# A change to a kernel

A Trainium2 kernel in Tile. Each change is traced through the code before it is run; then its result is given, and at the end why.

## The inputs

From the reference program:

~~~python
D_MODEL = 2048
BATCH = 1
SEQ = 256
DEPTH = 1
D_MIX = D_MODEL
MLSTM_WIDTH = D_MIX // 2
MLSTM_HEADS = 4
MLSTM_HEAD_DIM = MLSTM_WIDTH // MLSTM_HEADS
MLSTM_CHUNK = 128
CONV_WIDTH = 4
S5_WIDTH = D_MIX - MLSTM_WIDTH
S5_GROUP = 16
S5_GROUPS = S5_WIDTH // S5_GROUP
S5_STATE = 64
S5_DT_MIN = 1e-3
S5_DT_MAX = 1e-1
PEER_HEADS = 8
PEER_NKEYS = 128
PEER_EXPERTS = PEER_NKEYS * PEER_NKEYS
PEER_TOPK = 16
PEER_QDIM = 256
PEER_BLOCK = 128
RMS_EPS = 1e-6
N_IN = 4 * MLSTM_WIDTH + 2 * MLSTM_HEADS + S5_WIDTH
HEAD_DIM = 128
SB_HEADS = 6
SB_BLOCK = 128
DIL_GROUPS = ((128, 1), (512, 4), (2048, 16))
DIL_HEADS_PER_GROUP = 2
DIL_HEADS = DIL_HEADS_PER_GROUP * len(DIL_GROUPS)
GLA_HEADS = 4
GLA_DK = 128
GLA_DV = 256
GLA_GATE_RANK = 16
GLA_GATE_TAU = 16.0
GLA_CHUNK = 64
N_BRANCH = 3
D_FF = -(-8 * D_MODEL // (3 * 256)) * 256
N_MOD = 6
EPS = 1e-6
SB_W = SB_HEADS * HEAD_DIM
DIL_W = DIL_HEADS * HEAD_DIM
DIL_OUT_W = DIL_HEADS_PER_GROUP * HEAD_DIM
def setup_inputs(seed=0):
    out = dict(first_inputs(seed))
    for name, value in second_inputs(seed + 1).items():
        if name != "x":
            out[name + "_2"] = value
    return out
def setup_inputs(seed=0):
    import zlib
    import numpy as np
    out = dict(_drawn_inputs(seed))
    spreads = {}
    factors = {'s5_lambda_re': 47.088,
     'norm1_gain_2': 8.0,
     'norm2_gain_2': 8.0,
     'sb_q_gain_2': 34.215,
     'sb_k_gain_2': 30.419,
     'dil_q_gain_2': 8.0,
     'dil_k_gain_2': 8.0,
     'b_gla_a_2': 8.0,
     'gla_out_gain_2': 8.0}
    for name, (base, spread) in spreads.items():
        noise = np.random.default_rng([zlib.crc32(name.encode()), seed]).standard_normal(out[name].shape)
        drawn = base * np.exp(spread * noise) if base else spread * noise
        out[name] = __import__('jax').numpy.asarray(drawn.astype(out[name].dtype))
    for name, factor in factors.items():
        out[name] = (out[name] * factor).astype(out[name].dtype)
    return out
~~~

## The kernel

This version passes the check below. Parts that the changes do not touch are left out, as marked.

~~~python
import math
from contextlib import ExitStack, contextmanager
import numpy as np
import concourse.bass as bass
import concourse.bacc as bacc
import concourse.tile as tile
from concourse import mybir
from concourse.bass_utils import run_bass_kernel_spmd
F32 = mybir.dt.float32
F32R = mybir.dt.float32r
BF16 = mybir.dt.bfloat16
I32 = mybir.dt.int32
# ... lines 13 to 15 left out
OP = mybir.AluOpType
# ... lines 17 to 19 left out
D = 2048
T = 256
# ... lines 22 to 30 left out
ADA = 80, 160
# ... lines 32 to 64 left out
        return z.reshape(128, -1)
    dt = np.broadcast_to(a["s5_log_dt"][0][:, None], (64, 64))
    o["s5p"] = np.concatenate([gp(a["s5_lambda_re"][0]), gp(a["s5_lambda_im"][0]), gp(dt),
                               gp(a["s5_b_re"][0]), gp(a["s5_b_im"][0]),
                               gp(a["s5_c_re"][0].transpose(0, 2, 1)), gp(a["s5_c_im"][0].transpose(0, 2, 1))], axis=1)
    o["s5d"] = rows(a["s5_d"][0].reshape(2, 4, 8, 16).transpose(1, 0, 2, 3))
    glu = a["s5_glu_w"][0].reshape(8, 8, 16, 2, 16)
    bd = np.zeros((8, 16, 8, 2, 8, 16), glu.dtype)
    for g8 in range(8):
        bd[g8, :, :, :, g8, :] = glu[:, g8].transpose(1, 0, 2, 3)
    o["glu"] = bd.reshape(128, 8 * 2 * 128)
    o["w_out"] = pack(a["w_out"][0], [512] * 4)
    o["wq"] = pack(a["peer_wq"][0], [512] * 4)
    o["subk"] = a["peer_subkeys"][0].transpose(2, 0, 1).reshape(128, 256)
    o["peer_u"] = pack(a["peer_u"][0].T, [512] * 32)
    o["peer_v"] = a["peer_v"][0]
    o["fg_row"] = rows(a["final_g"])
    o["c"] = a["c_2"]
    o["w_ada"] = a["w_ada_2"][0].T
    w = a["w_in_2"][0]
    cut = np.cumsum([768] * 6 + [512, 512, 1024, 1024, 16])
    sq, sk, sv, dq, dk, dv, gq, gk, gv, gr, ga, gates = np.split(w, cut, axis=1)
    o["w_in_2"] = pack(np.concatenate([ga, gq, gk, gv, sq, sk, sv, dq, dk, dv, gr], axis=1), W2_TILES)
    gates = gates.reshape(D, 3, 4, 512)
    o["w_gates"] = pack(np.concatenate([gates[:, b, n] for n in range(4) for b in range(3)], axis=1), [512] * 12)
    o["w_br"] = np.concatenate([pack(a[f"w_br_{b}_2"][0], [512] * 4) for b in ("sb", "dil", "gla")])
    o["w_out_2"] = pack(a["w_out_2"][0], [512] * 4)
    wf = a["w_ffn_in_2"][0].reshape(D, 2, 22, 256).transpose(0, 2, 1, 3).reshape(D, -1)
    o["w_ffn_in"] = pack(wf, [512] * 22)
    o["w_ffn_out"] = pack(a["w_ffn_out_2"][0], [512] * 4)
    hg = [cols(a[f"{n}_2"][0]) for n in ("sb_q_gain", "sb_k_gain", "dil_q_gain", "dil_k_gain", "gla_out_gain")]
    o["vecs2"] = np.concatenate([cols(a["norm1_gain_2"][0]), cols(a["norm2_gain_2"][0]), cols(a["b_ada_2"][0])] + hg,
                                axis=1)
    o["w_gla_a"] = a["w_gla_a_2"][0]
    o["b_gla_a"] = rows(a["b_gla_a_2"][0])
    return {k: np.ascontiguousarray(v) for k, v in o.items()}
def later(f):
    yield from f()
class Kern:
    def __init__(self, tc, A, ctx):
        self.tc, self.nc, self.A, self.ctx = tc, tc.nc, A, ctx
        self.side = [[], [], []]
        self.GB, self.heads = {}, set()
    def pool(self, name, bufs=1, space=None):
        return self.ctx.enter_context(self.tc.tile_pool(name=name, bufs=bufs, space=space) if space is not None
                                      else self.tc.tile_pool(name=name, bufs=bufs))
    def dump(self, name, ap):
        if name in self.A:
            self.nc.sync.dma_start(self.A[name], ap)
    def add_side(self, gen, q=0):
        self.side[q].append(gen)
    def step(self, n=1):
        for q in self.side:
            for _ in range(n):
                while q:
                    try:
                        next(q[0])
# ... lines 122 to 129 stand in the diff
        self.c = c = self.pool("const")
        self.act = self.pool("act")
        self.psG = self.pool("psg", 4, PSUM)
        self.psS = self.pool("pss", 4, PSUM)
        self.dram = self.pool("dram", 1, DRAM)
        jp = c.tile([128, 128], I32, name="jp")
        nc.gpsimd.iota(jp, pattern=[[1, 128]], base=0, channel_multiplier=-1)
        self.ident = c.tile([128, 128], F32, name="ident")
        nc.vector.tensor_scalar(self.ident, jp, 0.0, None, op0=OP.is_equal)
        self.tri = c.tile([128, 128], F32, name="tri")
        nc.vector.tensor_scalar(self.tri, jp, 0.0, None, op0=OP.is_ge)
        self.ones = c.tile([128, 128], F32, name="ones")
        nc.vector.memset(self.ones, 1.0)
        self.jp = jp
        self.iota = c.tile([128, 128], F32, name="iota")
        nc.gpsimd.iota(self.iota, pattern=[[1, 128]], base=0, channel_multiplier=0,
                       allow_small_or_imprecise_dtypes=True)
        self.macc = c.tile([128, 192], F32, name="macc")
        self.vecs = c.tile([128, 8 * 16], F32, name="vecs")
    def bank(self):
        return self.psS.tile([128, 512], F32, name="b")
    @contextmanager
    def stream(self, raws, sc, splits):
        old = getattr(self, "st", None), getattr(self, "stp", None)
        with self.tc.tile_pool(name="stream", bufs=1) as st:
            self.st, self.stp = st, (raws, sc, splits)
            yield
        self.st, self.stp = old
    def raw(self, src, n):
        r = self.st.tile([128, RC], F32, name="raw", bufs=self.stp[0])
        self.nc.sync.dma_start(r[:, :n], src)
        return r
    def split(self, r, n):
        nc = self.nc
        _, sc, bufs = self.stp
        h = self.st.tile([128, sc], F32R, name="wh", bufs=bufs)
        l = self.st.tile([128, sc], F32R, name="wl", bufs=bufs)
        nc.scalar.activation(h[:, :n], r, AF.Copy)
        nc.vector.tensor_tensor(l[:, :n], r, h[:, :n].bitcast(F32), op=OP.subtract)
        return h, l
    def gemm(self, wname, widths, KT, xh, xl, cb, steps=1, base=0, ks=None):
        nc, w = self.nc, self.A[wname]
        off = base
        ka, kb = ks or (0, KT)
        sc = self.stp[1]
        for i, wn in enumerate(widths):
            P = [self.psG.tile([128, 512], F32, name="g") for _ in range(2)]
            per = RC // wn
            sub = max(1, sc // wn)
            for k0 in range(ka, kb, per):
                kn = min(per, kb - k0)
                r = self.raw(bass.AP(tensor=w.tensor, offset=w.offset + off + 128 * k0 * wn,
                                     ap=[[kn * wn, 128], [1, kn * wn]]), kn * wn)
                for j0 in range(0, kn, sub):
                    jn = min(sub, kn - j0)
                    h, l = self.split(r[:, j0 * wn:(j0 + jn) * wn], jn * wn)
                    for j in range(jn):
# ... lines 187 to 202 left out
    def rsqrt(self, pool, v, name, bufs):
        V = self.nc.vector
# ... lines 205 to 208 left out
        for _ in range(3):
# ... lines 210 to 221 left out
    def load(self, p, src):
        ss = p.tile([128, 2, 4], F32, name="lss")
        X = []
# ... lines 225 to 237 left out
    def norm_T(self, X, r, xh, xl, work, gain, shift=None):
        nc, V = self.nc, self.nc.vector
        for q in range(4):
# ... lines 241 to 245 left out
            for k2 in range(2):
# ... lines 247 to 250 left out
                for i in range(2):
# ... lines 252 to 254 left out
                    if shift is None:
                        nc.scalar.activation(xh[:, k], pi, AF.Copy, scale=g)
                        V.scalar_tensor_tensor(xl[:, k], pi, g, xh[:, k].bitcast(F32), op0=OP.mult, op1=OP.subtract)
                    else:
                        nc.scalar.activation(v[:, i], pi, AF.Identity, scale=g, bias=shift[:, k:k + 1])
# ... lines 260 to 262 left out
    def s5_params(self, p):
# ... lines 264 to 269 left out
        def sm():
            n[0] += 1
            return p.tile([128, 32], F32, name=f"s5s{n[0]}")
        V = nc.vector
        dt, mag, th = sm(), sm(), sm()
        nc.scalar.activation(dt, ldt, AF.Exp)
        V.tensor_tensor(mag, lre, dt, op=OP.mult)
        V.tensor_tensor(th, lim, dt, op=OP.mult)
        nc.scalar.activation(mag, mag, AF.Exp)
        MAGIC = 12582912.0
        k = sm()
        V.tensor_scalar(k, th, 1.0 / (2 * math.pi), MAGIC, op0=OP.mult, op1=OP.add)
        V.tensor_scalar(k, k, MAGIC, None, op0=OP.subtract)
# ... lines 283 to 289 left out
        ab = sm()
# ... lines 291 to 295 left out
        sn, cs = sm(), sm()
        nc.scalar.activation(sn, th, AF.Sin)
        nc.scalar.activation(cs, ab, AF.Sin, scale=-1.0, bias=hp)
        V.tensor_tensor(ar, mag, cs, op=OP.mult)
        V.tensor_tensor(ai, mag, sn, op=OP.mult)
        den, t1, t2, fr, fi, am = sm(), sm(), sm(), sm(), sm(), sm()
        V.tensor_tensor(den, lre, lre, op=OP.mult)
        V.tensor_tensor(t1, lim, lim, op=OP.mult)
        V.tensor_tensor(den, den, t1, op=OP.add)
        V.reciprocal(den, den)
        V.tensor_scalar(am, ar, 1.0, None, op0=OP.subtract)
        yield
        V.tensor_tensor(t1, am, lre, op=OP.mult)
        V.tensor_tensor(t2, ai, lim, op=OP.mult)
        V.tensor_tensor(t1, t1, t2, op=OP.add)
        V.tensor_tensor(fr, t1, den, op=OP.mult)
        V.tensor_tensor(t1, ai, lre, op=OP.mult)
        V.tensor_tensor(t2, am, lim, op=OP.mult)
        V.tensor_tensor(t1, t1, t2, op=OP.subtract)
        V.tensor_tensor(fi, t1, den, op=OP.mult)
# ... lines 316 to 351 left out
        nc, V, q5 = self.nc, self.nc.vector, self.s5
# ... lines 353 to 408 left out
        nc, V = self.nc, self.nc.vector
# ... lines 410 to 432 left out
    def s5_states(self, p):
        E, Vt = self.nc.gpsimd, self.Vt
        S = self.S = p.tile([128, 32, 2, 32], F32, name="s5b")
        a8r, a8i = self.a8
        E.memset(S[:, 0], 0.0)
        for c in range(31):
            t1 = p.tile([128, 2, 32], F32, name="s5t1", bufs=2)
            t2 = p.tile([128, 2, 32], F32, name="s5t2", bufs=2)
            E.tensor_tensor(t1, a8r, S[:, c], op=OP.mult)
            E.tensor_tensor(t2, a8i, S[:, c, ::-1, :], op=OP.mult)
            E.tensor_tensor(t1, t1, Vt[:, c], op=OP.add)
            E.tensor_tensor(S[:, c + 1], t1, t2, op=OP.add)
            if c % 2:
                yield
        for _ in range(12):
            yield
    def s5_out(self, p, q, yg):
        nc, V, q5 = self.nc, self.nc.vector, self.s5
# ... lines 451 to 490 left out
    def s5_glu(self, p, yg, ys):
        nc, V = self.nc, self.nc.vector
# ... lines 493 to 500 left out
        for _ in range(20):
# ... lines 502 to 527 left out
    def mlstm_gates(self, p, gt):
        nc, V = self.nc, self.nc.vector
# ... lines 530 to 533 left out
        nc.scalar.activation(e, e, AF.Exp, scale=-1.0)
        nc.scalar.activation(e, e, AF.Ln, bias=1.0)
        V.tensor_scalar(lf, x, 0.0, None, op0=OP.min)
        V.tensor_tensor(lf, lf, e, op=OP.subtract)
# ... lines 538 to 555 left out
        V.tensor_scalar(mu, mu, 0.0, None, op0=OP.max)
# ... lines 557 to 560 left out
        nc.scalar.activation(w0, w0, AF.Exp)
        self.m0, self.w0 = m0, w0
        cm = p.tile([128, 128], F32, name="mg_cm")
        V.tensor_scalar(cm, self.jp, 0.0, NEG, op0=OP.is_gt, op1=OP.mult)
        self.cm = cm
        yield
    def mlstm_head(self, p, h, qT, kT, V1, hm):
        nc, V = self.nc, self.nc.vector
        for _ in range(2):
            yield
        hh = h % 2
        qh = [qT[:, 2 * hh + i] for i in range(2)]
        kh = [kT[:, 2 * hh + i] for i in range(2)]
# ... lines 574 to 577 left out
        for i in range(2):
            b = self.bank()
            nc.tensor.matmul(b[:, :257], kw[:, i * 128:(i + 1) * 128], V1[:, 0, hh], start=True, stop=True)
            nc.scalar.activation(C0[:, i], b[:, :257], AF.Copy)
        yield
        for c in range(2):
# ... lines 584 to 586 left out
            sm = p.tile([128, 8], F32, name="ml_sm", bufs=2)
            M, em, si, den, rc, ss = (sm[:, i:i + 1] for i in range(6))
            V.tensor_reduce(M, rm, axis=AX.X, op=OP.max)
            a = self.mg_a[:, 0, c * 4 + h:c * 4 + h + 1]
            if c:
                V.tensor_tensor(M, M, self.m0[:, h:h + 1], op=OP.max)
                V.tensor_tensor(si, self.m0[:, h:h + 1], M, op=OP.subtract)
                nc.scalar.activation(si, si, AF.Exp)
# ... lines 595 to 598 left out
            nc.scalar.activation(em, em, AF.Exp, scale=-1.0)
            V.tensor_scalar(M, M, -1.0, None, op0=OP.mult)
            nc.scalar.activation(rm, rm, AF.Exp, bias=M)
# ... lines 602 to 610 left out
            nc.tensor.matmul(b[:, :257], wt, V1[:, c, hh], start=True, stop=True)
            num = p.tile([128, 257], F32, name="ml_num", bufs=2)
            if c:
# ... lines 614 to 616 left out
                nc.scalar.activation(num, b2[:, :257], AF.Copy, scale=si)
# ... lines 618 to 632 left out
    def phase_a(self):
        nc, V, A = self.nc, self.nc.vector, self.A
        with ExitStack() as ex:
            xh = self.act.tile([128, KD, T], F32R, name="xh")
            xl = self.act.tile([128, KD, T], F32R, name="xl")
            with self.tc.tile_pool(name="pa0", bufs=1) as p0:
                nc.gpsimd.dma_start(self.vecs, A["vecs"])
                X, _, r = self.load(p0, A["x"])
# ... lines 641 to 648 left out
            self.add_side(self.s5_params(s5))
            self.add_side(later(lambda: self.s5_taps(s5, 0)))
# ... lines 651 to 663 left out
            self.add_side(self.s5_all(s5, uT, ys))
            self.add_side(self.mlstm_gates(mp, gt), 1)
# ... lines 666 to 669 left out
            def cb(i, P):
                half, kind = divmod(i, 4)
                if kind == 3:
# ... lines 673 to 675 left out
                    return self.add_side(fin(half, og), 1)
# ... lines 677 to 689 left out
                for n in range(4):
# ... lines 691 to 693 left out
                    nc.scalar.activation(y, zp[:, n, 0:T], AF.Copy, scale=cw(0))
# ... lines 695 to 698 left out
                if kind:
                    for h in range(2):
                        self.add_side(self.mlstm_head(mp, half * 2 + h, cur[1], cur[2], cur[0], hm), 1 + h)
            def fin(half, og):
                while not {2 * half, 2 * half + 1} <= self.heads:
# ... lines 704 to 709 left out
            while self.side[0]:
                self.step()
            X = [self.xx.tile([128, D], F32, name=f"X{tb}") for tb in range(2)]
# ... lines 713 to 720 left out
            def mix_hm():
                for q in range(2):
                    for tb in range(2):
# ... lines 724 to 726 left out
                        for n in range(4):
# ... lines 728 to 730 left out
                            nc.scalar.activation(mix_h[:, k, t], bn, AF.Copy, scale=g)
# ... lines 732 to 734 left out
            self.add_side(mix_hm(), 1)
# ... lines 736 to 739 left out
    def mixer_out(self, X, mix_h, mix_l):
        nc, V, A = self.nc, self.nc.vector, self.A
# ... lines 742 to 753 left out
        self.drain()
# ... lines 755 to 757 left out
    def ada(self, cr, j0, j1, every=1):
        nc = self.nc
        nc.gpsimd.dma_start(cr, bass.AP(tensor=self.A["c"].tensor, offset=self.A["c"].offset, ap=[[0, 128], [1, D]]))
        for _ in range(4):
            yield
        nc.scalar.activation(cr, cr, AF.Silu)
        for _ in range(6):
            yield
        w = self.A["w_ada"]
        for j in range(j0, j1):
# ... lines 768 to 771 left out
            for _ in range(every):
                yield
    def peer_scores(self, p, w, xh, xl):
        nc, V, A = self.nc, self.nc.vector, self.A
# ... lines 776 to 790 left out
        def cb(i, P):
            for tb in range(2):
# ... lines 793 to 803 left out
                self.add_side(tops(i, tb, sc))
        self.gemm("wq", [512] * 4, KD, xh, xl, cb)
    def peer_choose(self, w, off):
        nc, V = self.nc, self.nc.vector
        i1T, i2T, wT = self.i1T, self.i2T, self.wT
        for tb in range(2):
# ... lines 810 to 854 left out
            nc.scalar.activation(tv, tv, AF.Exp)
# ... lines 856 to 864 left out
    def peer_u(self, p, AT, xh, xl):
        nc, V = self.nc, self.nc.vector
# ... lines 867 to 882 left out
        self.drain()
    def peer_gates(self, AT):
        nc, V, E = self.nc, self.nc.vector, self.nc.gpsimd
# ... lines 886 to 888 left out
        for t0 in range(0, T, 4):
            b = self.bank()
            for n in range(2):
# ... lines 892 to 895 left out
                E.tensor_tensor(O2[:, n], O2[:, n], bc(self.wT), op=OP.mult)
# ... lines 897 to 912 left out
    def peer_v(self, p, AT, steps=1):
        nc, V = self.nc, self.nc.vector
# ... lines 915 to 940 left out
        self.drain()
        return P
    def peer(self, xh, xl):
        nc, V, A = self.nc, self.nc.vector, self.A
# ... lines 945 to 947 left out
        with self.tc.tile_pool(name="pu", bufs=1) as pu:
# ... lines 949 to 958 left out
            self.add_side(self.peer_choose(w, off))
            self.add_side(self.peer_gates(AT))
# ... lines 961 to 969 left out
            self.add_side(self.ada(z[:, 0], 0, ADA[0], 3), 1)
            P = self.peer_v(pu, AT, steps=1)
        def final_norm(p, p0):
            X = [p0.tile([128, D], F32, name="adac"), p.tile([128, D], F32, name="X1")]
# ... lines 974 to 1003 left out
        V = self.nc.vector
# ... lines 1005 to 1011 left out
        V = self.nc.vector
        m = self.mod(3 * i + 1)
        V.tensor_scalar(m, m, 1.0, None, op0=OP.add)
# ... lines 1015 to 1024 left out
    def masks(self, p):
        nc, V = self.nc, self.nc.vector
# ... lines 1027 to 1033 left out
        V.tensor_scalar(self.tris, jp, 0.0, None, op0=OP.is_lt)
# ... lines 1035 to 1042 left out
        for g, dil in enumerate((1, 4, 16)):
            m = p.tile([128, 384], F32, name="w0", bufs=2)
            V.tensor_scalar(m, df, 0.0, NEG, op0=OP.is_lt, op1=OP.mult)
            if 128 * dil < T:
                m2 = p.tile([128, 384], F32, name="w1", bufs=2)
                V.tensor_scalar(m2, df, 128.0 * dil, NEG, op0=OP.is_gt, op1=OP.mult)
                V.tensor_tensor(m, m, m2, op=OP.add)
            if dil > 1:
                mi = p.tile([128, 384], I32, name="w2", bufs=2)
                V.tensor_scalar(mi, di, dil - 1, None, op0=OP.bitwise_and)
                m2 = p.tile([128, 384], F32, name="w1", bufs=2)
                V.tensor_copy(m2, mi)
                V.tensor_scalar(m2, m2, 0.0, NEG, op0=OP.is_gt, op1=OP.mult)
                V.tensor_tensor(m, m, m2, op=OP.add)
            yield
            for hh in range(2):
                slope = 2.0 ** (-8.0 * (2 * g + hh + 1) / 6.0)
                b = p.tile([128, 384], F32, name=f"dbias{g}{hh}")
                V.scalar_tensor_tensor(b, df, -float(np.float32(slope)), m, op0=OP.mult, op1=OP.add)
                self.dbias.append(b)
            yield
        ii = p.tile([128, 128], I32, name="w0", bufs=2)
        nc.gpsimd.iota(ii, pattern=[[1, 128]], base=0, channel_multiplier=0)
        jj = p.tile([128, 128], I32, name="w1", bufs=2)
        nc.gpsimd.iota(jj, pattern=[[0, 128]], base=0, channel_multiplier=1)
        V.tensor_tensor(ii, ii, jj, op=OP.bitwise_xor)
        xf = p.tile([128, 128], F32, name="w2", bufs=2)
        V.tensor_copy(xf, ii)
        m2 = p.tile([128, 128], F32, name="w1", bufs=2)
        V.tensor_scalar(m2, jp, 0.0, 1000.0, op0=OP.is_lt, op1=OP.mult)
        V.tensor_tensor(xf, xf, m2, op=OP.add)
        self.glm = []
        glm = self.pb.tile([128, 7, 128], U8, name="t", bufs=3)
        for lv in range(-1, 6):
            m = glm[:, lv + 1]
            V.tensor_scalar(m, xf, float(2 ** (lv + 1)), None, op0=OP.is_lt)
            self.glm.append(m)
        V.tensor_copy(self.tri64, self.tri)
        V.memset(self.tri64[0:64, 64:128], 0.0)
        yield
    def headnorm(self, p, s, n):
        nc, V = self.nc, self.nc.vector
        sq = p.tile([128, 512], F32, name="hsq")
        nc.scalar.activation(sq[:, :n * 128], s, AF.Square)
        ss = p.tile([128, n], F32, name="hss", bufs=2)
        V.tensor_reduce(ss, sq[:, :n * 128].rearrange("p (h d) -> p h d", h=n), axis=AX.X, op=OP.add)
        r = self.rstd(p, ss, 128, "hrs")
        sv = s.rearrange("p (h d) -> p h d", h=n)
        V.tensor_tensor(sv, sv, r[:, :, None].to_broadcast([128, n, 128]), op=OP.mult)
    def sb_head(self, p, h):
        nc, V = self.nc, self.nc.vector
        q, k = self.sbqk[:, h], self.sbqk[:, 6 + h]
        b = self.bank()
        nc.tensor.matmul(b[:, 0:256], k[:, 0:128], q, start=True, stop=False, skip_group_check=True)
        nc.tensor.matmul(b[:, 256:384], k[:, 128:256], q[:, 128:256], start=False, stop=True, skip_group_check=True)
        z = p.tile([128, 384], F32, name="w0", bufs=2)
        e = p.tile([128, 384], F32, name="w1", bufs=2)
        lb = p.tile([128, 384], F32, name="w2", bufs=2)
        nc.scalar.activation(z, b[:, :384], AF.Copy, scale=128.0 ** -0.5)
# ... lines 1102 to 1108 stand in the diff
        b = self.bank()
# ... lines 1110 to 1116 stand in the diff
        v = self.vsb
        b = self.bank()
        vs = lambda tb: v[:, tb, h * 128:(h + 1) * 128]
        nc.tensor.matmul(b[:, 0:256], vs(0), lb[:, 0:256], start=True, stop=False, skip_group_check=True)
        nc.tensor.matmul(b[:, 128:256], vs(1), lb[:, 256:384], start=False, stop=True, skip_group_check=True)
        self.put_ob(h, slice(0, 256), b[:, 0:256])
        yield
    def put_ob(self, k, t, src, scale=None):
        nc, V = self.nc, self.nc.vector
        h, l = self.obh[:, k, t], self.obl[:, k, t]
        if scale is None:
            nc.scalar.activation(h, src, AF.Copy)
            V.tensor_tensor(l, src, h.bitcast(F32), op=OP.subtract)
        else:
            nc.scalar.activation(h, src, AF.Copy, scale=scale)
# ... lines 1132 to 1140 stand in the diff
            b = self.bank()
            nc.tensor.matmul(b[:, 0:128], q[:, 0:128], k[:, 0:128], start=True, stop=False, skip_group_check=True)
            nc.tensor.matmul(b[:, 128:384], q[:, 128:256], k, start=False, stop=True, skip_group_check=True)
            e = e3[g][:, 0]
            V.scalar_tensor_tensor(e, b[:, :384], 128.0 ** -0.5, self.dbias[hd], op0=OP.mult, op1=OP.add)
            m = p.tile([128, 2], F32, name="dmx", bufs=2)
            for tb, s in enumerate((slice(0, 128), slice(128, 384))):
                V.tensor_reduce(m[:, tb:tb + 1], e[:, s], axis=AX.X, op=OP.max)
            nm = p.tile([128, 2], F32, name="dnm", bufs=2)
            V.tensor_scalar(nm, m, -1.0, None, op0=OP.mult)
            for tb, s in enumerate((slice(0, 128), slice(128, 384))):
                nc.scalar.activation(e[:, s], e[:, s], AF.Exp, bias=nm[:, tb:tb + 1], accum_out=sm[:, g, tb:tb + 1])
            nc.scalar.activation(lse[:, g], sm[:, g], AF.Ln)
# ... lines 1154 to 1160 stand in the diff
        nc.scalar.activation(lse, lse, AF.Exp)
        V.tensor_tensor(m, lse[:, 0], lse[:, 1], op=OP.add)
        V.tensor_tensor(m, m, lse[:, 2], op=OP.add)
        V.tensor_tensor(sm, sm, m[:, None, :].to_broadcast([128, 3, 2]), op=OP.mult)
        V.reciprocal(sm, sm)
        V.tensor_tensor(sm, sm, lse, op=OP.mult)
        yield
        pts = []
        for g in range(3):
            e = E[g]
            for tb, s in enumerate((slice(0, 128), slice(128, 384))):
                V.tensor_scalar(e[:, s], e[:, s], sm[:, g, tb:tb + 1], None, op0=OP.mult)
            b = self.transpose4([e[:, i * 128:(i + 1) * 128] for i in range(3)])
            pt = e3[g][:, 1]
            nc.scalar.activation(pt, b[:, :384], AF.Copy)
            pts.append(pt)
            yield
        o = self.bank()
        for g in range(3):
            vs = lambda tb: self.vdil[:, tb, (2 * g + hh) * 128:(2 * g + hh + 1) * 128]
            nc.tensor.matmul(o[:, 0:256], vs(0), pts[g][:, 0:256], start=g == 0, stop=False, skip_group_check=True)
            nc.tensor.matmul(o[:, 128:256], vs(1), pts[g][:, 256:384], start=False, stop=g == 2, skip_group_check=True)
        self.put_ob(6 + hh, slice(0, 256), o[:, 0:256])
        yield
    def gla(self, p, aT):
        nc, V, E = self.nc, self.nc.vector, self.nc.gpsimd
        wa = p.tile([16, 512], F32, name="T5")
        nc.gpsimd.dma_start(wa, self.A["w_gla_a"])
        ba = p.tile([128, 512], F32, name="hsq")
        nc.gpsimd.dma_start(ba, self.A["b_gla_a"])
        C = self.gqk[:, 8:12]
        for tb in range(2):
            b = self.bank()
            nc.tensor.matmul(b, aT[:, tb * 128:(tb + 1) * 128], wa, start=True, stop=True)
            x = p.tile([128, 512], F32, name="w0", bufs=2)
            e = p.tile([128, 512], F32, name="w1", bufs=2)
            V.tensor_tensor(x, b, ba, op=OP.add)
            V.scalar_tensor_tensor(e, x, -1.0, x, op0=OP.mult, op1=OP.min)
            nc.scalar.activation(e, e, AF.Exp)
            nc.scalar.activation(e, e, AF.Ln, bias=1.0)
            V.scalar_tensor_tensor(x, x, 0.0, e, op0=OP.min, op1=OP.subtract)
            V.tensor_scalar(x, x, 1.0 / 16, None, op0=OP.mult)
            yield
            b = self.bank()
            for h in range(4):
                nc.tensor.matmul(b[:, h * 128:(h + 1) * 128], x[:, h * 128:(h + 1) * 128], self.tri64,
                                 start=h == 0, stop=h == 3, skip_group_check=True)
            nc.scalar.activation(C[:, :, tb * 128:(tb + 1) * 128], b.rearrange("p (h t) -> p h t", h=4), AF.Copy)
            yield
        q, k = self.gqk[:, 0:4], self.gqk[:, 4:8]
        SC = p.tile([128, 3, 4, 128], F32, name="gSC")
        caus = self.tri[:, None, :].to_broadcast([128, 4, 128])
        def pairs(blocks, qe, ke, mask):
            for bi, (jb, ib) in blocks:
                b = self.bank()
                for h in range(4):
                    nc.tensor.matmul(b[:, h * 128:(h + 1) * 128], ke[:, h, jb * 128:(jb + 1) * 128],
                                     qe[:, h, ib * 128:(ib + 1) * 128], start=h == 0, stop=h == 3,
                                     skip_group_check=True)
                bv = b.rearrange("p (h i) -> p h i", h=4)
                if mask is None:
                    nc.scalar.activation(SC[:, bi], bv, AF.Copy)
                elif mask is caus:
                    V.tensor_tensor(SC[:, bi], bv, caus, op=OP.mult)
                else:
                    V.copy_predicated(SC[:, bi], mask[:, None, :].to_broadcast([128, 4, 128]), bv)
        diag = ((0, (0, 0)), (1, (1, 1)))
        C4 = C.rearrange("p h (n c) -> p h n c", c=64)
        for lv in (7, 6, 5, 4, 3, 2, 1, 0):
            Dt = p.tile([128, 4, T], F32, name="w0", bufs=2)
            qe = p.tile([128, 4, T], F32, name="w1", bufs=2)
            ke = p.tile([128, 4, T], F32, name="w2", bufs=2)
            if lv < 6:
                hb = 2 ** lv
                for h in range(4):
# ... lines 1236 to 1242 stand in the diff
                lefts = (0, 2) if lv == 6 else (0, 1)
                for n in range(4):
                    if n in lefts:
                        V.tensor_tensor(D4[:, :, n], last(n), C4[:, :, n], op=OP.subtract)
                        if lv == 7 and n == 0:
                            V.tensor_tensor(D4[:, :, n], D4[:, :, n], last(1), op=OP.add)
                    elif lv == 7 and n == 3:
# ... lines 1250 to 1256 stand in the diff
            yield
            if lv == 7:
                pairs(((2, (0, 1)),), qe, ke, None)
            else:
                pairs(diag, qe, ke, caus if lv == 6 else self.glm[lv + 1])
            yield
        pairs(diag, q, k, self.glm[0])
        yield
        self.o_gla = []
        for h in range(4):
            for ib in range(2):
                b = self.bank()
                v = lambda jb: self.vgla[:, jb, h * 256:(h + 1) * 256]
                if ib:
                    nc.tensor.matmul(b[:, :256], SC[:, 2, h], v(0), start=True, stop=False)
                nc.tensor.matmul(b[:, :256], SC[:, ib, h], v(ib), start=not ib, stop=True)
                o = self.oG[:, ib, h * 256:(h + 1) * 256]
                sq = p.tile([128, 256], F32, name="w0", bufs=2)
                ss = p.tile([128, 1], F32, name="gss", bufs=2)
                nc.scalar.activation(sq, b[:, :256], AF.Square, accum_out=ss)
                r = self.rstd(p, ss, 256, "grs")
                V.tensor_scalar(o, b[:, :256], r, None, op0=OP.mult)
                yield
    def gla_out(self, half, rg):
        nc, V = self.nc, self.nc.vector
        for tb in range(2):
            z = self.oG[:, tb, half * 512:(half + 1) * 512]
            V.tensor_tensor(z, z, rg[:, tb], op=OP.mult)
            b = self.transpose4([z[:, n * 128:(n + 1) * 128] for n in range(4)])
            for n in range(4):
                self.put_ob(8 + half * 4 + n, slice(tb * 128, tb * 128 + 128), b[:, n * 128:(n + 1) * 128],
                            self.v2[:, 132 + n % 2:133 + n % 2])
            yield
    def phase_c(self, get_x):
        nc, V, A = self.nc, self.nc.vector, self.A
        tp = self.tc.tile_pool
        self.xp = self.pool("xp")
        x2d = self.dram.tile([T, D], F32, name="x2d")
        self.modulation()
        with ExitStack() as ex2:
            with tp(name="pn", bufs=1) as pn:
                X, r1, r2 = get_x(pn, self.xp)
                xh = self.act.tile([128, KD, T], F32R, name="xh")
                xl = self.act.tile([128, KD, T], F32R, name="xl")
                self.norm_T(X, r2, xh, xl, pn, self.gain(0), self.mod(0))
                for tb in range(2):
                    for hf in range(2):
                        s = slice(hf * RC, (hf + 1) * RC)
                        x2 = pn.tile([128, RC], F32, name="x2", bufs=2)
                        nc.scalar.activation(x2, X[tb][:, s], AF.Copy, scale=r1[:, tb:tb + 1])
                        nc.gpsimd.dma_start(x2d[tb * 128:(tb + 1) * 128, s], x2)
            with ExitStack() as ex:
                w = ex.enter_context(tp(name="pat", bufs=1))
                self.obh = w.tile([128, 16, T], F32R, name="obh")
                self.obl = w.tile([128, 16, T], F32R, name="obl")
                self.gqk = w.tile([128, 12, T], F32, name="T1")
                self.vgla = w.tile([128, 2, 1024], F32, name="T2")
                self.oG = w.tile([128, 2, 1024], F32, name="oG")
                aT = self.pb.tile([16, T], F32, name="t", bufs=3)
                self.add_side(self.masks(w))
                def heads(P, n, dst, h0, gains):
                    for tb in range(2):
                        s = self.pb.tile([128, 512], F32, name="e", bufs=2)
                        nc.scalar.activation(s[:, :n * 128], P[tb][:, :n * 128], AF.Copy)
                        self.headnorm(w, s[:, :n * 128], n)
                        b = self.transpose4([s[:, i * 128:(i + 1) * 128] for i in range(n)])
                        for i in range(n):
                            nc.scalar.activation(dst[:, h0 + i, tb * 128:(tb + 1) * 128], b[:, i * 128:(i + 1) * 128],
                                                 AF.Copy, scale=gains(h0 + i))
                sbg = lambda h: self.v2[:, 128 + h // 6:129 + h // 6]
                dlg = lambda h: self.v2[:, 130 + h // 6:131 + h // 6]
                def qk_cols(P, c0, n, h0, scale):
                    for tb in range(2):
                        s = self.pb.tile([128, 512], F32, name="e", bufs=2)
                        nc.scalar.activation(s[:, :n * 128], P[tb][:, c0:c0 + n * 128], AF.Copy, scale=scale)
                        b = self.transpose4([s[:, i * 128:(i + 1) * 128] for i in range(n)])
                        V.tensor_copy(self.gqk[:, h0:h0 + n, tb * 128:(tb + 1) * 128],
                                      b[:, :n * 128].rearrange("p (h t) -> p h t", h=n))
                def cb(i, P):
                    if i == 0:
                        for tb in range(2):
                            s = w.tile([128, 16], F32, name="pga", bufs=2)
                            V.tensor_copy(s, P[tb][:, 0:16])
                            b = self.bank()
                            nc.tensor.transpose(b[0:16, 0:128], s, self.ident)
                            V.tensor_copy(aT[:, tb * 128:(tb + 1) * 128], b[0:16, 0:128])
                        qk_cols(P, 16, 2, 0, 128.0 ** -0.5)
                    elif i == 1:
                        qk_cols(P, 0, 2, 2, 128.0 ** -0.5)
                    elif i == 2:
                        qk_cols(P, 0, 4, 4, 1.0)
                    elif i < 5:
                        for tb in range(2):
                            nc.scalar.activation(self.vgla[:, tb, (i - 3) * 512:(i - 2) * 512], P[tb], AF.Copy)
                        if i == 4:
                            self.add_side(self.gla(w, aT))
                    elif i < 8:
                        if i == 5:
                            self.sbqk = w.tile([128, 12, T], F32, name="T3")
                            self.vsb = w.tile([128, 2, 768], F32, name="vsb")
                        heads(P, 4, self.sbqk, 4 * (i - 5), sbg)
                    elif i < 10:
                        wd = 512 if i == 8 else 256
# ... lines 1360 to 1366 stand in the diff
                            self.vdil = w.tile([128, 2, 768], F32, name="T2")
                        heads(P, 4, self.dqk, 4 * (i - 10), dlg)
                    elif i < 15:
                        wd = 512 if i == 13 else 256
                        for tb in range(2):
                            nc.scalar.activation(self.vdil[:, tb, (i - 13) * 512:(i - 13) * 512 + wd], P[tb][:, :wd],
# ... lines 1373 to 1379 stand in the diff
                        rg = self.rg[:, i - 15]
                        for tb in range(2):
                            nc.scalar.activation(rg[:, tb], P[tb], AF.Silu)
                        self.add_side(self.gla_out(i - 15, rg))
                self.adat = self.xp.tile([128, D], F32, name="adac")
                self.add_side(self.ada(self.adat, ADA[0], ADA[1], 3), 1)
                self.gemm("w_in_2", W2_TILES, KD, xh, xl, cb)
                yh = yl = None
                bases = (0, 768 * D, 1024 * D)
                yb = []
                for n in range(4):
                    gates = w.tile([128, 2, 3, 512], F32, name=("T1", "T3")[n % 2])
                    def cb_g(i, P):
                        for tb in range(2):
# ... lines 1394 to 1400 stand in the diff
                        def cb_b(i, P):
                            for tb in range(2):
                                g = gates[:, tb, br]
                                y = yb[n // 2][:, n % 2 * 2 + tb]
                                if br == 0:
                                    V.tensor_tensor(y, g, P[tb], op=OP.mult)
                                else:
                                    V.tensor_tensor(g, g, P[tb], op=OP.mult)
                                    nc.gpsimd.tensor_tensor(y, y, g, op=OP.add)
                        self.gemm("w_br", [512], kn, self.obh[:, k0:k0 + kn], self.obl[:, k0:k0 + kn], cb_b,
                                  base=bases[br] + n * kn * 128 * 512)
                yh = self.act.tile([128, KD, T], F32R, name="xh")
                yl = self.act.tile([128, KD, T], F32R, name="xl")
                for n in range(4):
                    for tb in range(2):
                        t = slice(tb * 128, tb * 128 + 128)
                        b = self.transpose4([yb[n // 2][:, n % 2 * 2 + tb, i * 128:(i + 1) * 128] for i in range(4)])
                        bv = b.rearrange("p (k t) -> p k t", k=4)
                        nc.scalar.activation(yh[:, 4 * n:4 * n + 4, t], bv, AF.Copy)
                        V.tensor_tensor(yl[:, 4 * n:4 * n + 4, t], bv, yh[:, 4 * n:4 * n + 4, t].bitcast(F32),
                                        op=OP.subtract)
            px = ex2.enter_context(tp(name="px2", bufs=1))
            X = [px.tile([128, D], F32, name=f"X{tb}") for tb in range(2)]
# ... lines 1424 to 1429 stand in the diff
                    for tb in range(2):
                        s = slice(i * 512, (i + 1) * 512)
                        y = p.tile([128, 512], F32, name="oy", bufs=2)
                        V.tensor_tensor(y, gr[:, s], P[tb], op=OP.mult)
                        V.tensor_tensor(X[tb][:, s], X[tb][:, s], y, op=OP.add)
                        self.sumsq(p, ss[:, tb, i:i + 1], X[tb][:, s])
                self.gemm("w_out_2", [512] * 4, KD, yh, yl, cb_o)
                xh = self.act.tile([128, KD, T], F32R, name="xh")
                xl = self.act.tile([128, KD, T], F32R, name="xl")
                self.norm_T(X, self.norm_r(p, ss), xh, xl, p, self.gain(1), self.mod(3))
                for tb in range(2):
                    self.dump(f"d_x{tb}", X[tb])
            with tp(name="pf", bufs=1) as p:
                fh = p.tile([128, FT, T], F32R, name="fh")
                fl = p.tile([128, FT, T], F32R, name="fl")
                def cb_f(i, P):
                    for tb in range(2):
                        t = slice(tb * 128, tb * 128 + 128)
                        s = p.tile([128, 256], F32, name="fs", bufs=2)
                        nc.scalar.activation(s, P[tb][:, 0:256], AF.Silu)
                        V.tensor_tensor(s, s, P[tb][:, 256:512], op=OP.mult)
                        b = self.transpose4([s[:, n * 128:(n + 1) * 128] for n in range(2)])
                        bv = b[:, :256].rearrange("p (k t) -> p k t", k=2)
                        h = fh[:, 2 * i:2 * i + 2, t]
                        nc.scalar.activation(h, bv, AF.Copy)
                        V.tensor_tensor(fl[:, 2 * i:2 * i + 2, t], bv, h.bitcast(F32), op=OP.subtract)
                self.add_side(self.ada(self.adat, ADA[1], 192, 4), 1)
                self.gemm("w_ffn_in", [512] * 22, KD, xh, xl, cb_f)
                self.drain()
                gr = self.gate_row(p, 1)
                def cb_z(i, P):
                    for tb in range(2):
                        s = slice(i * 512, (i + 1) * 512)
                        y = p.tile([128, 512], F32, name="oy", bufs=2)
                        V.tensor_tensor(y, gr[:, s], P[tb], op=OP.mult)
                        V.tensor_tensor(y, X[tb][:, s], y, op=OP.add)
                        nc.gpsimd.dma_start(A["out"][tb * 128:(tb + 1) * 128, s], y)
                self.gemm("w_ffn_out", [512] * 4, FT, fh, fl, cb_z)
def build(tc, A, phases="abc"):
    with ExitStack() as ctx:
        k = Kern(tc, A, ctx)
        k.setup()
        k.h1d = k.dram.tile([T, D], F32, name="h1d")
        k.pb = ctx.enter_context(tc.tile_pool(name="pb", bufs=1))
        ctx.enter_context(k.stream(4, 512, 4))
        if phases == "c":
            for _ in k.ada(k.act.tile([128, D], F32, name="xl"), 0, ADA[0]):
                pass
            def X(p, _):
                return k.load(p, A["x2"])
        else:
            with tc.tile_pool(name="xx", bufs=1) as k.xx:
                if "a" in phases:
                    X, ss = k.phase_a()
                    if phases == "a":
                        return k.dump("out", k.h1d)
                    r = k.norm_r(k.xx, ss)
                else:
                    X, _, r = k.load(k.xx, A["h1"])
# ... lines 1489 to 1494 left out
            X = k.peer(xh, xl)
        if "c" in phases:
            k.phase_c(X)
        else:
            with tc.tile_pool(name="pz", bufs=1) as p:
                X, r, _ = X(p, p)
# ... lines 1501 to 1504 left out
def kernel(**inputs):
    arrays = layout(inputs)
    nc = bacc.Bacc("TRN2", target_bir_lowering=False, num_devices=1)
    A = {k: nc.dram_tensor(f"in_{k}", v.shape, mybir.dt.from_np(v.dtype), kind="ExternalInput").ap()
         for k, v in arrays.items()}
    A["out"] = nc.dram_tensor("out_0", (T, D), F32, kind="ExternalOutput").ap()
# ... lines 1511 to 1514 left out
~~~

## The check

Each version is built for the chip and then run in the instruction-level simulator with its race detector on. The run must end, and the outputs must be finite and agree with the reference within bounds. A version can fail by a data race, a semaphore race, a deadlock, NaN or inf, wrong values, a read of memory that it has not written, or a refusal by the build. The simulator fills memory that was never written with NaN and refuses most reads of bytes that still belong to an earlier tile. Tile gives a tile its slot at its first write; tiles of one tag take their slots in the order in which the code first writes them, while other ready work may be reordered; a deadlock over slots is found when the kernel is built.

## Change 1, to the kernel above

~~~diff
--- before.py
+++ after.py
@@ -122,8 +122,8 @@
                         break
                     except StopIteration:
                         q.pop(0)
-    def drain(self):
-        while any(self.side):
+    def drain(self, qs=(0, 1, 2)):
+        while any(self.side[q] for q in qs):
             self.step()
     def setup(self):
         nc = self.nc
@@ -1102,7 +1102,8 @@
         V.scalar_tensor_tensor(e, z, -1.0, z, op0=OP.mult, op1=OP.min)
         nc.scalar.activation(e, e, AF.Exp)
         nc.scalar.activation(e, e, AF.Ln, bias=1.0)
-        yield
+        for _ in range(2):
+            yield
         V.scalar_tensor_tensor(lb, z, 0.0, e, op0=OP.min, op1=OP.subtract)
         V.tensor_tensor(z, lb, z, op=OP.subtract)
         V.tensor_tensor(z, z, self.sbm, op=OP.mult)
@@ -1110,7 +1111,8 @@
         nc.tensor.matmul(b[:, 0:256], self.tris, z[:, 0:256], start=True, stop=False, skip_group_check=True)
         nc.tensor.matmul(b[:, 128:256], self.ones, z[:, 256:384], start=False, stop=False, skip_group_check=True)
         nc.tensor.matmul(b[:, 256:384], self.tris, z[:, 256:384], start=False, stop=True, skip_group_check=True)
-        yield
+        for _ in range(2):
+            yield
         V.tensor_tensor(lb, lb, b[:, :384], op=OP.add)
         nc.scalar.activation(lb, lb, AF.Exp)
         V.tensor_tensor(lb, lb, self.sbm, op=OP.mult)
@@ -1132,9 +1134,9 @@
             V.scalar_tensor_tensor(l, src, scale, h.bitcast(F32), op0=OP.mult, op1=OP.subtract)
     def dil_pair(self, p, hh):
         nc, V = self.nc, self.nc.vector
-        E, sm = [], p.tile([128, 3, 2], F32, name="dsm")
+        E, sm = [], p.tile([128, 3, 2], F32, name="dsm", bufs=2)
         e3 = [p.tile([128, 2, 384], F32, name=f"w{i}", bufs=2) for i in range(3)]
-        lse = p.tile([128, 3, 2], F32, name="dlse")
+        lse = p.tile([128, 3, 2], F32, name="dlse", bufs=2)
         for g in range(3):
             hd = 2 * g + hh
             q, k = self.dqk[:, hd], self.dqk[:, 6 + hd]
@@ -1154,7 +1156,7 @@
             V.tensor_tensor(lse[:, g], lse[:, g], m, op=OP.add)
             E.append(e)
             yield
-        m = p.tile([128, 2], F32, name="dmm")
+        m = p.tile([128, 2], F32, name="dmm", bufs=2)
         V.tensor_tensor(m, lse[:, 0], lse[:, 1], op=OP.max)
         V.tensor_tensor(m, m, lse[:, 2], op=OP.max)
         V.tensor_tensor(lse, lse, m[:, None, :].to_broadcast([128, 3, 2]), op=OP.subtract)
@@ -1236,7 +1238,7 @@
                     cv = C[:, h].rearrange("p (n c) -> p n c", c=2 * hb)
                     V.tensor_tensor(Dt[:, h].rearrange("p (n c) -> p n c", c=2 * hb), cv,
                                     cv[:, :, hb - 1:hb].to_broadcast([128, T // (2 * hb), 2 * hb]), op=OP.subtract)
-                V.scalar_tensor_tensor(Dt, Dt, -1.0, Dt, op0=OP.mult, op1=OP.min)
+                nc.scalar.activation(Dt, Dt, AF.Abs)
             else:
                 D4 = Dt.rearrange("p h (n c) -> p h n c", c=64)
                 last = lambda n: C4[:, :, n, 63:64].to_broadcast([128, 4, 64])
@@ -1250,7 +1252,7 @@
                         V.tensor_tensor(D4[:, :, n], C4[:, :, n], last(2), op=OP.add)
                     else:
                         V.tensor_copy(D4[:, :, n], C4[:, :, n])
-            nc.scalar.activation(Dt, Dt, AF.Exp)
+            nc.scalar.activation(Dt, Dt, AF.Exp, scale=-1.0 if lv < 6 else 1.0)
             yield
             V.tensor_tensor(qe, q, Dt, op=OP.mult)
             E.tensor_tensor(ke, k, Dt, op=OP.mult)
@@ -1360,7 +1362,7 @@
                         for tb in range(2):
                             nc.scalar.activation(self.vsb[:, tb, (i - 8) * 512:(i - 8) * 512 + wd], P[tb][:, :wd], AF.Copy)
                         for h in (range(4), range(4, 6))[i - 8]:
-                            self.add_side(self.sb_head(w, h))
+                            self.add_side(self.sb_head(w, h), h % 2 * 2)
                     elif i < 13:
                         if i == 10:
                             self.dqk = w.tile([128, 12, T], F32, name="T1")
@@ -1373,7 +1375,7 @@
                                                  AF.Copy)
                         if i == 14:
                             for hh in range(2):
-                                self.add_side(self.dil_pair(w, hh))
+                                self.add_side(self.dil_pair(w, hh), hh * 2)
                     else:
                         if i == 15:
                             self.rg = w.tile([128, 2, 2, 512], F32, name="T3")
@@ -1394,7 +1396,7 @@
                             nc.scalar.activation(gates[:, tb, i], P[tb], AF.Sigmoid)
                     self.gemm("w_gates", [512] * 3, KD, xh, xl, cb_g, base=n * 3 * D * 512)
                     if n == 0:
-                        self.drain()
+                        self.drain((0, 2))
                         yb = [w.tile([128, 4, 512], F32, name=nm) for nm in ("T2", "oG")]
                         self.dump("d_ob", self.obh.rearrange("p a b -> p (a b)").bitcast(F32))
                     for br, (k0, kn) in enumerate(((0, 6), (6, 2), (8, 8))):
@@ -1424,6 +1426,7 @@
             for tb in range(2):
                 nc.gpsimd.dma_start(X[tb], x2d[tb * 128:(tb + 1) * 128])
             with tp(name="po", bufs=1) as p:
+                self.drain()
                 gr = self.gate_row(p, 0)
                 ss = p.tile([128, 2, 4], F32, name="xss")
                 def cb_o(i, P):
~~~

### Trace

1. The hunks, in order.
 - `drain` takes `qs`. Its default is all three side lists.
 - `sb_head`: two single yields become two yields each. Tags `w0`, `w1`, `w2` and one `psS` bank stay live longer.
 - `dil_pair`: `dsm`, `dlse` and `dmm` go to `bufs=2`.
 - `gla`, `lv < 6`: the VectorE `min(-x, x)` on `Dt` becomes a ScalarE `Abs`, and `Exp` gets `scale=-1.0`.
 - `sb_head` is queued on list `h % 2 * 2`, `dil_pair` on `hh * 2`.
 - The drain at n == 0 covers lists 0 and 2 only. A full `self.drain()` is added in pool `po` before `gate_row(p, 0)`.

2. `drain`. `self.side = [[], [], []]` has indices 0 to 2, so `(0, 1, 2)` is legal and the default equals `any(self.side)`. `step` still advances every list. `drain((0, 2))` ends when lists 0 and 2 are empty; list 1 may keep its generator.

3. The `gla` arithmetic. Before, Dt became min(-x, x) = -|x|, then exp(Dt). Now Dt becomes |x|, then exp(-1.0·|x|), which is the same value. For `lv` 7 and 6 the scale is 1.0, as before. `Dt` is fp32 in SBUF, [128, 4, 256], 1024 elements per partition, legal for ScalarE. The Trainium skill's ScalarE page lists abs among the cheap functions present in every table set, with a 1-ULP budget, so no table switch is forced. `Dt` is fully written by the per-`h` subtracts for h = 0..3 before the in-place read. The exponent stays at or below 0, so nothing overflows.

4. Could two `sb_head` generators hold more than the two slots of `w0`, `w1`, `w2`? One head holds one z, one e and one lb. List 0 runs heads 0, 2, 4 in series and list 2 runs 1, 3, 5. A list starts its next generator only after `q.pop(0)`, so at any point of the emission there are at most two heads, one tile per tag each. That is exactly two slots.

5. What of `gla` on list 0 beside head 1 on list 2? In a level, `gla` holds one Dt, one qe and one ke. Lv 7's tiles have their last reads in `pairs` before lv 6 writes its own. So `gla` holds one slot per tag and head 1 the other. Suppose Dt(7), z(head 1), Dt(6), Dt(5) are first written in that order: Dt(6) takes Dt(7)'s slot and Dt(5) takes Dt(6)'s, because Tile allocates from a free pool. Head 1's longer life does not block them. In the final part, `sq` has one `w0` live at a time.

6. `dil_pair` holds `e3[0..2]`, one per tag, from the score pass to the output matmuls. Pair 0 sits behind `gla` and heads 0, 2, 4 on list 0; pair 1 behind heads 1, 3, 5 on list 2. Whatever the pairing across lists, each list holds one tile per tag, so two suffice. `sm` and `lse` live across yields in both pairs: with one slot, pair 1's first `accum_out` would wait on pair 0 to finish. The two slots now match two pairs. `dmm` is dead within its own yield-free stretch. `dmx` and `dnm` too live only between two yields and already have two.

7. Banks. `sb_head` holds one `psS` bank across two yields, so two heads hold two of four. `transpose4`, `pairs` and the output matmuls take banks that are written and read without a yield between. Two free banks remain for these. Each group starts in its own bank, so `start=True` on one head clears no bits of the other.

8. Do the list 2 readers come after their writers? Head 1 reads `vsb` columns 128:256 and head 3 columns 384:512, both written at i = 8 before `add_side`; head 5 reads 640:768, written at i = 9. `sbqk` was filled at i = 5 to 7. `sbm` and `tris` come from `masks`, queued on list 0 before the gemm; its printed part has about eight yields, against eight weight tiles of several trips each. Pair 1 is queued at i = 14 after `dqk` and `vdil` are written. `dbias` is also from `masks`. `obh` rows: h = 0..5, 6 + hh, 8 and up are disjoint.

9. Do the reused `T` tags get their old readers before the new writes? `rg` (T3) at i = 15 replaces `sbqk`. Each list needs 3 × 5 = 15 yields for its heads, where the single list needed 6 × 3 = 18. Tiles 9 to 14 come between, with RC = 1024 (two halves of D) and per = 2 at width 512, eight trips each for the full ones. `dqk` (T1) and `vdil` (T2) wait on `gla`, which is still first after `masks` on list 0. Gates n = 0 (T1) follow `dqk`; the pairs read it in their first three yields, and now run side by side. That side is earlier than before.

10. The smaller drain. At n == 0 the new tiles are `yb` on T2 and `oG`; their old readers are `dil_pair`, `gla` and `gla_out`, all on lists 0 or 2. `rg` is read by `gla_out` on list 0, drained before gates n = 1 take T3. List 1 holds `ada(self.adat, ADA[0], ADA[1], 3)`. Its `adat` lies in `xp`, not in `w`, so it outlives `w`. The inner lines of `ada` are left out.

11. Is any modulation column read before that `ada` finishes? Between the two drains the printed code uses gates, `w_br` and transposes, no `mod` or `gain`. `gate_row(p, 0)`, `gain(1)` and `mod(3)` follow the full drain in `po`. The next `ada` on the same `adat` is queued later still. The columns are complete at each read.

12. Space grows by three tiny tiles: 24, 24 and 8 bytes, about 96 bytes with padding. The total cannot be formed, and the growth is small.

13. The riskiest new access is the shared `w0`–`w2` rotation between list 0 and list 2. It closes on one live tile per tag per list with `bufs=2`. The deferred `ada` closes on `self.drain()` before `gate_row(p, 0)`. No fault was found; the forecast is a pass, with leftover doubt on slots and hidden lines.

Verdict before the run: it passes the check (chance of passing: 86 in 100).

### Result

The version passed the check.

## Why change 1 passed

A near version deadlocked:

~~~text
DeadlockException: Deadlock detected!
Tile dsm_23345 (needed by I-23359, InstActivation from kernel.py::1154) is waiting for a slot of tag 'dsm' (without tag= or offset=, a tile's tag is its name) of pool 'pat' (bufs=1); all of that tag's slots are held by dsm_23324.
Tile dmx_23437 (needed by I-23438, InstTensorReduce from kernel.py::1150) is waiting for a slot of tag 'dmx' (without tag= or offset=, a tile's tag is its name) of pool 'pat' (bufs=2); all of that tag's slots are held by dmx_23354, dmx_23402.
[cut]
~~~

From that version to this one:

~~~diff
--- before.py
+++ after.py
@@ -1135,7 +1135,7 @@
     def dil_pair(self, p, hh):
         nc, V = self.nc, self.nc.vector
-        E, sm = [], p.tile([128, 3, 2], F32, name="dsm")
+        E, sm = [], p.tile([128, 3, 2], F32, name="dsm", bufs=2)
         e3 = [p.tile([128, 2, 384], F32, name=f"w{i}", bufs=2) for i in range(3)]
-        lse = p.tile([128, 3, 2], F32, name="dlse")
+        lse = p.tile([128, 3, 2], F32, name="dlse", bufs=2)
         for g in range(3):
             hd = 2 * g + hh
@@ -1157,5 +1157,5 @@
             E.append(e)
             yield
-        m = p.tile([128, 2], F32, name="dmm")
+        m = p.tile([128, 2], F32, name="dmm", bufs=2)
         V.tensor_tensor(m, lse[:, 0], lse[:, 1], op=OP.max)
         V.tensor_tensor(m, m, lse[:, 2], op=OP.max)
~~~

The change puts `dil_pair` 0 and 1 on two lists (`hh * 2`), so their bodies interleave. Each pair's `sm` lives from the first `accum_out=sm[:, g, tb:tb + 1]` to the last `V.tensor_scalar(e[:, s], e[:, s], sm[:, g, tb:tb + 1], ...)`, across several yields. This is where the change could most easily have broken. The line that holds it is `p.tile([128, 3, 2], F32, name="dsm", bufs=2)`, with the same for `dlse`.

The near version had one slot. Its message says dsm_23345 (needed by I-23359) waits for a slot held by dsm_23324: pair 1's first accumulation waits for pair 0. Pair 1's `m` cannot be released, because its reader `V.tensor_tensor(lse[:, g], lse[:, g], m, op=OP.add)` comes after the `Ln` of that stalled sum. Dmx_23354 and dmx_23402 are likely pair 1's `m` for g = 0 and 1; they fill both `dmx` slots. Dmx_23437, likely pair 0's for g = 2, then waits, so pair 0 never frees `dsm`.

The deciding rule is in the message: a tile waits while all slots of its tag are held. The tool notes add that a tag's tiles are first written in code order. With two slots, pair 1 proceeds. `dlse` has the same lifetime pattern; the printed message does not name it.

The trace in hindsight. Step 6 decided it: it saw that `sm` and `lse` live across yields and that with one slot pair 1's first `accum_out` waits for pair 0. It did not carry this on to the two `dmx` slots that close the cycle.

Step 8 is false in "its printed part has about eight yields": the printed part of `masks` has seven, two in each of three trips and one at the end. Step 5 is loose in giving all of lv 7's tiles their last reads in `pairs`: `pairs` reads `qe` and `ke`, while `Dt` is last read earlier, by the two products that write them, so its conclusion stands.

Step 9's timing rested on the unprinted stepping inside `gemm` and on `RC`, inferred from `hf * RC`; step 10 rested partly on the unprinted body of `ada`. The pass settles in the build and the simulator the doubts of step 13 on slots and hidden lines; it settles nothing about the timing on the chip.

To carry over. When generators that ran in series are put on separate lists, check each single-slot tag whose tile lives across a yield, and follow which other tags the stalled generator then keeps full.
